# A change to a kernel

A Trainium2 kernel in raw Bass. Each change is traced through the code before it is run; then its result is given, and at the end why.

## The inputs

From the reference program:

~~~python
D_MODEL = 1024
BATCH = 1
SEQ = 512
DEPTH = 1
CHUNK = 64
MEM_LEN = 256
EPS = 1e-6
S5_WIDTH = D_MODEL // 2
S5_GROUP_DIM = 16
S5_GROUPS = S5_WIDTH // S5_GROUP_DIM
S5_STATE = 64
SGU_WIDTH = D_MODEL // 2
SGU_GROUPS = 4
SGU_GROUP_DIM = SGU_WIDTH // SGU_GROUPS
SGU_BLOCK = 2 * CHUNK
XA_HEADS = 4
XA_HEAD_DIM = 128
XA_WIDTH = XA_HEADS * XA_HEAD_DIM
N_BRANCHES = 3
D_FF = -(-8 * D_MODEL // (3 * 256)) * 256
SPLITS = (S5_WIDTH, S5_WIDTH + SGU_WIDTH, S5_WIDTH + 2 * SGU_WIDTH,
          S5_WIDTH + 2 * SGU_WIDTH + XA_WIDTH)
IN_WIDTH = S5_WIDTH + 2 * SGU_WIDTH + XA_WIDTH + N_BRANCHES * D_MODEL
kernel_name = "hybrid_s5_gmlp_memxattn_block"
~~~

The reference program's inputs, by name, type and shape:

~~~text
x: float32 [1, 512, 1024]
mem: float32 [1, 256, 1024]
g_mix: float32 [1, 1024]
w_in: float32 [1, 1024, 5120]
b_gate: float32 [1, 3072]
a_re: float32 [1, 32, 64]
a_im: float32 [1, 32, 64]
log_dt: float32 [1, 32]
bm_re: float32 [1, 32, 64, 16]
bm_im: float32 [1, 32, 64, 16]
cm_re: float32 [1, 32, 16, 64]
cm_im: float32 [1, 32, 16, 64]
d_skip: float32 [1, 512]
w_glu: float32 [1, 512, 512]
b_glu: float32 [1, 512]
g_sgu: float32 [1, 512]
beta_sgu: float32 [1, 512]
w_s: float32 [1, 4, 128, 128]
b_s: float32 [1, 4, 128]
g_mem: float32 [1, 1024]
w_kv: float32 [1, 1024, 1024]
w_a_out: float32 [1, 512, 1024]
w_b_out: float32 [1, 512, 1024]
w_c_out: float32 [1, 512, 1024]
w_out: float32 [1, 1024, 1024]
g_ffn: float32 [1, 1024]
w_gate: float32 [1, 1024, 2816]
w_up: float32 [1, 1024, 2816]
w_down: float32 [1, 2816, 1024]
g_final: float32 [1024]
~~~

## The kernel

This version passes the check below. Parts that the changes do not touch are left out, as marked.

~~~python
from contextlib import ExitStack
import concourse.bass as bass
import numpy as np
from concourse import mybir
P = 128
D = 1024
T = 512
M = 256
KD = D // P
WB = 512
KB = WB // P
FF = 2816
KF = FF // P
HEADS = 4
EPS = 1e-6
SCALE = 128.0 ** -0.5
TILE = 1024
BLOCKS = 16
ROUND = 4
ROUNDS = BLOCKS // ROUND
L = 4
NC = T // L
CH = 32
T_ZA, T_ZV = 0, 4
T_QK = 8
T_VU = 16
T_J1 = 24
T_J2 = T_J1 + 6 * 4
T_GLU = T_J2 + 2
T_WO = T_J2 + 14
T_FF = T_WO + KD
T_DN = T_FF + 4 * (KF // 2)
TILES = T_DN + KF
WARM_UP = 24
RAW = 2
NS = 2
C_GMIX, C_GMEM, C_GFFN, C_GFIN = 0, 8, 16, 24
C_BGATE = 32
C_BGLU = C_BGATE + 24
C_ID = C_BGLU + 4
C_ARE = C_ID + P
C_AIM, C_LDT = C_ARE + 16, C_ARE + 32
PADDED = BLOCKS + ROUND
C_BRE = C_ARE + 48
C_BIM = C_BRE + 16 * PADDED
C_CRE = C_BIM + 16 * PADDED
C_CIM = C_CRE + 256
C_D = C_CIM + 256
N_SMALL = C_D + 16
TWO_PI = 2 * np.pi
ROUNDER = 12582912.0
PI_HI = 6.28125
PI_MID = float(np.float32(round((TWO_PI - PI_HI) * 2 ** 20) / 2 ** 20))
PI_LO = float(np.float32(TWO_PI - PI_HI - PI_MID))
HALF_PI = float(np.float32(np.pi / 2))
SIN_MAX = 3.1415925
def build(nc, xt_d, mem_d, small_d, sgu_d, w_d, out_d):
    F = mybir.dt.float32
    R = mybir.dt.float32r
    ACT = mybir.ActivationFunctionType
    ALU = mybir.AluOpType
    AX = mybir.AxisListType.X
    ds = bass.ds
    with ExitStack() as ctx:
        def sem(name):
            return ctx.enter_context(nc.semaphore(name))
        base = (nc.sbuf_base + 63) // 64 * 64
        def at(name, off, shape, dt=F):
            return nc.alloc_sbuf_tensor_at(name, shape, dt, offset=off)
        o_raw = base
        o_hi = o_raw + RAW * 4096
        o_lo = o_hi + NS * 4096
        o_x = o_lo + NS * 4096
        o_h = o_x + 16384
        o_a = o_h + 32768
        o_b = o_a + 16384
        o_c = o_b + 32768
        o_u = o_c + 32768
        o_e = o_u + 8192
        o_f = o_e + 16384
        o_g = o_f + 8192
        o_s = o_g + 6144
        o_d = o_s + (N_SMALL * 4 + 63) // 64 * 64
        raw = at("raw", o_raw, [P, RAW, TILE])
        w_hi = at("w_hi", o_hi, [P, NS, TILE], R)
        w_lo = at("w_lo", o_lo, [P, NS, TILE], R)
        xT = at("xT", o_x, [P, KD, T])
        h_hi = at("h_hi", o_h, [P, KD, T], R)
        h_lo = at("h_lo", o_h + 16384, [P, KD, T], R)
        osq = at("osq", o_h, [P, KD, T])
        osum = at("osum", o_h + 16384, [P, 2, T])
        spread = at("spread", o_h + 20480, [P, 4, P])
        last_hi = at("last_hi", o_h + 22528, [P, TILE], R)
        last_lo = at("last_lo", o_h + 26624, [P, TILE], R)
        memf = at("memf", o_a, [P, KD, M])
        qT = at("qT", o_a, [P, HEADS, T])
        kT = at("kT", o_a + 8192, [P, HEADS, M])
        vM = at("vM", o_a + 12288, [P, 2, WB])
        mgf = at("mgf", o_a, [P, KD, T])
        vtok = at("vtok", o_b, [P, 4, WB])
        ug = at("ug", o_b + 8192, [P, KB, T])
        sgu = at("sgu", o_b + 16384, [P, 4, WB])
        prob = at("prob", o_b + 24576, [P, 8, M])
        bb_tmp = at("bb_tmp", o_b + 24576, [P, 4, BLOCKS, 16])
        ba = [at(f"ba{i}", o_b + 2048 * i, [P, ROUND, L, CH]) for i in range(2)]
        gt = [at(f"gt{i}", o_b + 4096 + 2048 * i, [P, ROUND, P]) for i in range(2)]
        ca = [at(f"ca{i}", o_b + 8192 + 4096 * i, [P, ROUND, L + 1, CH]) for i in range(2)]
        toep = at("toep", o_b + 16384, [P, ROUND, P])
        uc = at("uc", o_b + 18432, [P, ROUND, NC])
        rot = [at(f"rot{i}", o_b + 20480 + 2048 * i, [P, ROUND, NC]) for i in range(4)]
        st = [at(f"st{i}", o_b + 28672 + 2048 * i, [P, ROUND, NC]) for i in range(2)]
        ya_hi = at("ya_hi", o_b, [P, KB, T], R)
        ya_lo = at("ya_lo", o_b + 8192, [P, KB, T], R)
        y2f = at("y2f", o_b + 16384, [P, 2, T])
        mg_hi = at("mg_hi", o_b, [P, KD, T], R)
        mg_lo = at("mg_lo", o_b + 16384, [P, KD, T], R)
        m_hi = at("m_hi", o_c, [P, KD, M], R)
        m_lo = at("m_lo", o_c + 8192, [P, KD, M], R)
        yb_hi = at("yb_hi", o_c, [P, KB, T], R)
        yb_lo = at("yb_lo", o_c + 8192, [P, KB, T], R)
        y2_hi = at("y2_hi", o_c, [P, KB, T], R)
        y2_lo = at("y2_lo", o_c + 8192, [P, KB, T], R)
        tab_tmp = at("tab_tmp", o_c + 16384, [P, 4, BLOCKS, NC // 2])
        o_hiT = at("o_hiT", o_c + 16384, [P, HEADS, T], R)
        o_loT = at("o_loT", o_c + 24576, [P, HEADS, T], R)
        uT = at("uT", o_u, [P, KB, T])
        act_hi = at("act_hi", o_a, [P, KF, T], R)
        act_lo = at("act_lo", o_a + KF * T * 4, [P, KF, T], R)
        assert o_a + 2 * KF * T * 4 == o_e
        cosT = at("cosT", o_e, [P, BLOCKS, NC])
        sinT = at("sinT", o_e + 8192, [P, BLOCKS, NC])
        silu = at("silu", o_e, [P, 2, T])
        actf = at("actf", o_e + 4096, [P, 2, T])
        zg = at("zg", o_e, [P, 4, T])
        std = at("std", o_e + 10240, [P, T])
        mstd = at("mstd", o_f, [P, M])
        mrstd = at("mrstd", o_f + 1024, [P, M])
        pT = at("pT", o_f, [P, 2, 2, T])
        yaf = at("yaf", o_f, [P, KB, T])
        mf = at("mf", o_f, [P, 2, T])
        sq = at("sq", o_g, [P, 2, T])
        sqsum = at("sqsum", o_g + 4096, [P, T])
        th = at("th", o_g, [P, 2, T])
        prod = at("prod", o_g + 4096, [P, T])
        small = at("small", o_s, [P, N_SMALL])
        s5p = at("s5p", o_d, [P, 20, PADDED])
        o_d2 = o_d + 1600
        ones = at("ones", o_d2, [P, P])
        rstd = at("rstd", o_d2 + 512, [P, T])
        o_d3 = o_d2 + 2560
        (eps, hbias, stats, mv, vrs, vstd, smx, snm, ssum, srec, tstd, trstd, mtstd, mtrstd) = (
            at(n, o_d3 + 128 * i, shape) for i, (n, shape) in enumerate((
                ("eps", [P, 1]), ("hbias", [P, 28]), ("stats", [P, 4, 6]), ("mv", [P, 4, 2]), ("vrs", [P, 4]),
                ("vstd", [P, 4]), ("smx", [P, 16]), ("snm", [P, 16]), ("ssum", [P, 16]), ("srec", [P, 16]),
                ("tstd", [P, 4]), ("trstd", [P, 4]), ("mtstd", [P, 2]), ("mtrstd", [P, 2]))))
        assert o_d3 + 128 * 14 <= nc.sbuf_usable_end, o_d3 + 128 * 14 - nc.sbuf_usable_end
        bank = [ctx.enter_context(nc.psum_tensor(f"bank{i}", [P, T], F)) for i in range(8)]
        ident = small[:, C_ID:C_ID + P]
        def fv(t):
            return t.bitcast(F)
        def flat(ap):
            return ap.rearrange("p a b -> p (a b)")
        def sems(names):
            return [sem(n) for n in names.split()]
        raw_loaded = [sem(f"raw_loaded{i}") for i in range(RAW)]
        w_rounded, w_ready, w_half = sems("w_rounded w_ready w_half")
        w_used = sem("w_used")
        x_loaded = [sem(f"x_loaded{i}") for i in range(4)]
        vec_loaded, small_loaded, mem_loaded, sgu_loaded = sems("vec_loaded small_loaded mem_loaded sgu_loaded")
        consts, wst_masked = sems("consts wst_masked")
        dve_step = sem("dve_step")
        norms = {n: dict(zip(("sq", "sum", "ssq", "std", "hi", "lo"),
                             sems(" ".join(f"{n}_{k}" for k in ("sq", "sum", "ssq", "std", "hi", "lo")))))
                 for n in ("x", "m", "f")}
        tok_ssq, tok_std, rstd_ready, mrstd_ready = sems("tok_ssq tok_std rstd_ready mrstd_ready")
        za_taken, zv_taken, zq_taken, k_taken, v_taken, zu_scaled, zu_ready = sems(
            "za_taken zv_taken zq_taken k_taken v_taken zu_scaled zu_ready")
        var_ready, vstd_ready, vln_ready = sems("var_ready vstd_ready vln_ready")
        sgu_done, sgu_taken, yb_f, yb_hi_s, yb_lo_s = sems("sgu_done sgu_taken yb_f yb_hi_s yb_lo_s")
        sc_done, mx_ready, exp_done, p_ready = sems("sc_done mx_ready exp_done p_ready")
        pt_done, pt_act, pt_dve, pv_done, o_hi_s, o_lo_s = sems("pt_done pt_act pt_dve pv_done o_hi_s o_lo_s")
        dt_ready, ang_ready, trig_ready = sems("dt_ready ang_ready trig_ready")
        j1_g, j1_th, j1_merge = sems("j1_g j1_th j1_merge")
        uc_ready, bc_ready, gt_done, gt_ready, vin_done, st_ready, y_done, y_taken = sems(
            "uc_ready bc_ready gt_done gt_ready vin_done st_ready y_done y_taken")
        ya_hi_s, ya_lo_s, glu_th, y2_f, y2_hi_s, y2_lo_s = sems("ya_hi_s ya_lo_s glu_th y2_f y2_hi_s y2_lo_s")
        j2_g, j2_th, j2_prod, j2_m, j2_hi, j2_lo = sems("j2_g j2_th j2_prod j2_m j2_hi j2_lo")
        x1_ready = sem("x1_ready")
        ff_g, ff_u, ff_silu, ff_act, ff_hi, ff_lo = sems("ff_g ff_u ff_silu ff_act ff_hi ff_lo")
        dn_part, part_taken = sems("dn_part part_taken")
        dn_done, x2_ready, x2_sq, sum_dve, sum_pool, xg_ready = sems(
            "dn_done x2_ready x2_sq sum_dve sum_pool xg_ready")
        o_ssq, o_std, diag_ready, o_wide, o_rstd = sems("o_ssq o_std diag_ready o_wide o_rstd")
        out_dve, out_pool, out_stored = sems("out_dve out_pool out_stored")
        OUT_DVE, OUT_POOL = range(0, 6), range(6, KD)
        HALF = T // 2
        HALVES = (slice(0, HALF), slice(HALF, T))
        def before(eng, *sems):
            for x in sems:
                eng.drain().then_inc(x, 1)
        SCORE_BANK, PT_BANK = (0, 2, 0, 0), (2, 2, 0, 2)
        SGU_BANK = (6, 7, 0, 1)
        J2_TILE = [T_J2 + t for t in (0, 1, 4, 5, 8, 9, 10, 11)]
        J2_OUT = [T_J2 + t for t in (6, 7, 12, 13)]
        WIDE_BANKS = ((1, 2), (3, 4))
        Y_BANK, G_BANK = (2, 3, 6, 7), (0, 1, 4, 5)
        class Steps:
            def __init__(self, eng, s):
                self.eng, self.s, self.base, self.n = eng, s, 0, 0
            def go(self, ins):
                ins.then_inc(self.s, 1)
                self.n += 1
            def wait(self):
                self.eng.wait_ge(self.s, self.base + self.n)
            def link(self, ins):
                self.go(ins)
                self.wait()
            def enter(self, i, per):
                self.outer, self.per = self.base + self.n, per
                self.base, self.n = self.base + self.n + i * per, 0
            def leave(self, count):
                assert self.n == self.per, self.n
                self.base, self.n = self.outer + count * self.per, 0
        block = ctx.enter_context(nc.Block())
        @block.sync
        def _(sp):
            def load_weights(s, t, tile):
                sp.dma_start(raw[:, s, :], tile).then_inc(raw_loaded[s], 16)
            def load_x(i):
                sp.dma_start(xT[:, 2 * i:2 * i + 2, :], xt_d[:, 2 * i:2 * i + 2, :]).then_inc(x_loaded[i], 16)
            sp.dma_start(small[:, 0:C_ARE], small_d[:, 0:C_ARE]).then_inc(vec_loaded, 16)
            load_x(0)
            load_weights(0, 0, w_d[0, :, :])
            load_x(1)
            load_x(2)
            load_x(3)
            load_weights(1, 1, w_d[1, :, :])
            def next_weights(t):
                sp.wait_ge(w_ready, t + 1 - RAW)
                load_weights(t % RAW, t, w_d[t, :, :])
            next_weights(2)
            sp.dma_start(memf[:, :, :], mem_d).then_inc(mem_loaded, 16)
            next_weights(3)
            sp.dma_start(small[:, C_ARE:N_SMALL], small_d[:, C_ARE:N_SMALL]).then_inc(small_loaded, 16)
            next_weights(4)
            sp.dma_start(sgu[:, :, :], sgu_d).then_inc(sgu_loaded, 16)
            next_weights(5)
            with nc.sync.Fori(3, TILES // RAW) as i:
                for s in range(RAW):
                    sp.wait_ge(w_ready, i * RAW + (s + 1 - RAW))
                    load_weights(s, i * RAW + s, w_d[ds(i * RAW + s, 1), :, :].rearrange("a p n -> p (a n)"))
            for h, tokens in enumerate(HALVES):
                for k in (0, 1, 6, 2, 3, 7, 4, 5):
                    if k in OUT_DVE:
                        sp.wait_ge(out_dve, len(OUT_DVE) * h + k + 1)
                    else:
                        sp.wait_ge(out_pool, len(OUT_POOL) * h + k - OUT_POOL[0] + 1)
                    sp.dma_start(out_d[k, :, tokens], xT[:, k, tokens]).then_inc(out_stored, 16)
            sp.wait_ge(out_stored, 2 * 16 * KD)
        @block.gpsimd
        def _(pool):
            nc.gpsimd.memset(ones[:, :], 1.0)
            nc.gpsimd.memset(eps[:, :], EPS).then_inc(consts, 1)
            def low_weights(s, t):
                pool.wait_ge(w_rounded, t + 1)
                nc.gpsimd.tensor_tensor(w_lo[:, s, :], raw[:, s, :], fv(w_hi[:, s, :]),
                                        ALU.subtract).then_inc(w_ready, 1)
            def low_weights_in_halves(s, t):
                pool.wait_ge(w_rounded, t + 1)
                for j, done in enumerate((w_half, w_ready)):
                    c = slice(j * TILE // 2, (j + 1) * TILE // 2)
                    nc.gpsimd.tensor_tensor(w_lo[:, s, c], raw[:, s, c], fv(w_hi[:, s, c]),
                                            ALU.subtract).then_inc(done, 1)
            for t in range(NS):
                low_weights_in_halves(t, t)
            with nc.gpsimd.Fori(1, T_QK // NS) as i:
                for s in range(NS):
                    low_weights(s, i * NS + s)
            pool.wait_ge(sgu_loaded, 16)
            wst = sgu[:, 3, :].rearrange("p (g t) -> p g t", g=4)
            nc.gpsimd.affine_select(out=wst, in_=wst, pattern=[[0, 4], [1, P]], compare_op=ALU.is_ge,
                                    fill=0.0, base=0, channel_multiplier=-1).then_inc(wst_masked, 1)
            with nc.gpsimd.Fori(T_QK // NS, T_J1 // NS) as i:
                for s in range(NS):
                    low_weights_in_halves(s, i * NS + s)
            with nc.gpsimd.Fori(T_J1 // NS, TILES // NS - 1) as i:
                for s in range(NS):
                    low_weights(s, i * NS + s)
            low_weights(0, TILES - 2)
            pool.wait_ge(w_rounded, TILES)
            nc.gpsimd.tensor_tensor(last_lo[:, :], raw[:, 1, :], fv(last_hi[:, :]), ALU.subtract).then_inc(w_ready, 1)
            def sum_odd(h, tokens):
                pool.wait_ge(x2_sq, KD * h + 4)
                nc.gpsimd.tensor_tensor(osum[:, 1, tokens], osq[:, 1, tokens], osq[:, 3, tokens], ALU.add
                                        ).then_inc(sum_pool, 1)
                pool.wait_ge(x2_sq, KD * h + 6)
                pool.wait_ge(sum_pool, 2 * h + 1)
                nc.gpsimd.tensor_tensor(osum[:, 1, tokens], osum[:, 1, tokens], osq[:, 5, tokens], ALU.add
                                        ).then_inc(sum_pool, 1)
            def scale_out(h, tokens):
                pool.wait_ge(o_rstd, h + 1)
                for k in OUT_POOL:
                    pool.wait_ge(xg_ready, len(OUT_POOL) * h + k - OUT_POOL[0] + 1)
                    nc.gpsimd.tensor_tensor(xT[:, k, tokens], xT[:, k, tokens], rstd[:, tokens], ALU.mult
                                            ).then_inc(out_pool, 1)
            for step in (sum_odd, scale_out):
                for h, tokens in enumerate(HALVES):
                    step(h, tokens)
        @block.scalar
        def _(act):
            def round_weights(t, m=0, per=0):
                slot = t % NS
                act.wait_ge(raw_loaded[slot], 16 * (per // 2) * m + 16 * (t // 2 + 1))
                if t >= NS:
                    act.wait_ge(w_used, per * m + (t + 1 - NS))
                nc.scalar.activation(w_hi[:, slot, :], raw[:, slot, :], ACT.Copy).then_inc(w_rounded, 1)
            def square(s, src, k, width):
                if k >= 2:
                    act.wait_ge(s["sum"], k - 1)
                nc.scalar.activation(sq[:, k % 2, 0:width], src, ACT.Square).then_inc(s["sq"], 1)
            def root(out, src):
                return nc.scalar.activation(out, src, ACT.Sqrt, bias=eps[:, 0:1], scale=1.0 / D)
            def round_tile(s, dst, src, gain, k):
                nc.scalar.activation(dst[:, k, :], src[:, k, :], ACT.Copy,
                                     scale=small[:, gain + k:gain + k + 1]).then_inc(s["hi"], 1)
            act.wait_ge(consts, 1)
            nc.scalar.activation(tstd[:, 0:1], ones[:, 0:1], ACT.Copy)
            act.wait_ge(vec_loaded, 16)
            for k in range(KD):
                if k % 2 == 0:
# ... lines 331 to 334 left out
            for k in range(KD):
                square(norms["x"], xT[:, k, :], k, T)
                if k == 3:
                    round_weights(T_ZA + 2)
            act.wait_ge(mem_loaded, 16)
            for k in range(KD):
                round_tile(norms["m"], m_hi, memf, C_GMEM, k)
# ... lines 342 to 348 left out
            act.wait_ge(tok_ssq, 1)
            root(tstd[:, :], bank[6][:, 0:4]).then_inc(tok_std, 1)
            round_weights(T_ZV)
            act.wait_ge(norms["m"]["ssq"], 1)
# ... lines 353 to 355 left out
            round_weights(T_ZV + 1)
            act.wait_ge(small_loaded, 16)
            nc.scalar.activation(s5p[:, 0, 0:16], small[:, C_LDT:C_LDT + 16], ACT.Exp).then_inc(dt_ready, 1)
            round_weights(T_ZV + 2)
# ... lines 360 to 368 left out
            for c in range(4):
                nc.scalar.activation(vtok[:, c, :], bank[4 + c][:, :], ACT.Gelu_apprx_tanh,
                                     scale=trstd[:, c:c + 1]).then_inc(zv_taken, 1)
            for t in range(2, 6):
                round_weights(T_QK + t)
            act.wait_ge(var_ready, 4)
            nc.scalar.activation(vstd[:, :], mv[:, :, 1], ACT.Sqrt, bias=eps[:, 0:1]).then_inc(vstd_ready, 1)
            for t in range(6, 10):
                round_weights(T_QK + t)
            def softmax_exp(h):
                for tt in range(4):
                    act.wait_ge(mx_ready, 2 * h + tt // 2 + 1)
                    if h >= 2:
                        act.wait_ge(pt_done, h - 1)
                    i = 4 * h + tt
                    b = SCORE_BANK[h] + tt // 2
                    nc.scalar.activation(prob[:, i % 8, :], bank[b][:, (tt % 2) * M:(tt % 2 + 1) * M], ACT.Exp,
                                         bias=snm[:, i:i + 1], scale=SCALE, accum_out=ssum[:, i:i + 1]
                                         ).then_inc(exp_done, 1)
            def gelu_u(c):
                act.wait_ge(zu_scaled, c + 1)
                nc.scalar.activation(ug[:, c, :], ug[:, c, :], ACT.Gelu_apprx_tanh).then_inc(zu_ready, 1)
            def take_pt(h):
                act.wait_ge(pt_done, h + 1)
                if h >= 2:
                    act.wait_ge(pv_done, h - 1)
                nc.scalar.activation(pT[:, h % 2, 0, :], bank[PT_BANK[h]][:, :], ACT.Copy).then_inc(pt_act, 1)
            def round_o(h):
                act.wait_ge(pv_done, h + 1)
                nc.scalar.activation(o_hiT[:, h, :], bank[4 + h % 2][:, :], ACT.Copy).then_inc(o_hi_s, 1)
            def round_yb(g):
                act.wait_ge(yb_f, g + 1)
                nc.scalar.activation(yb_hi[:, g, :], ug[:, g, :], ACT.Copy).then_inc(yb_hi_s, 1)
            softmax_exp(0)
            softmax_exp(1)
# ... lines 404 to 430 left out
            def half_tanh(buf, src, bias):
                return nc.scalar.activation(buf, src, ACT.Tanh, bias=bias, scale=0.5)
            def gate(n, m, done, col):
                act.wait_ge(j1_g, 4 * m + (done + 1))
                half_tanh(th[:, n, :], th[:, n, :], hbias[:, ds(2 * m + (col + n), 1)]).then_inc(j1_th, 1)
            with nc.scalar.Fori(0, ROUNDS) as m:
                for n in range(2):
                    round_weights(T_J1 + 2 + n, m, 6)
# ... lines 439 to 441 left out
                for q in range(ROUND):
                    for j in range(L):
                        src = uT[32 * q:32 * q + 32, ds(m, 1), :].rearrange("p a (c j) -> p (a c) j", j=L)
                        ins = nc.scalar.activation(uc[32 * j:32 * j + 32, q, :], src[:, :, j], ACT.Copy)
                ins.then_inc(uc_ready, 1)
                for j in range(4, 7):
# ... lines 448 to 460 left out
            for c in range(KB):
                nc.scalar.activation(ya_hi[:, c, :], yaf[:, c, :], ACT.Copy).then_inc(ya_hi_s, 1)
            def gate0(g):
                act.wait_ge(j2_g, g + 1)
                half_tanh(zg[:, g % 4, :], zg[:, g % 4, :], hbias[:, g:g + 1]).then_inc(j2_th, 1)
            def round_merged(g):
                act.wait_ge(j2_m, g + 1)
                nc.scalar.activation(mg_hi[:, g, :], mf[:, g % 2, :], ACT.Copy).then_inc(j2_hi, 1)
            for n in range(2):
                round_weights(T_J2 + 2 + n)
                gate0(n)
            for t in range(2):
# ... lines 473 to 478 left out
                for c in (2 * t, 2 * t + 1):
                    act.wait_ge(y2_f, c + 1)
                    nc.scalar.activation(y2_hi[:, c, :], y2f[:, c % 2, :], ACT.Copy).then_inc(y2_hi_s, 1)
            for n in range(2):
                round_weights(T_J2 + 6 + n)
                gate0(2 + n)
            for g in (0, 2):
                round_weights(T_J2 + 8 + g // 2)
                round_merged(g)
                round_merged(g + 1)
            for n in range(4):
                round_weights(T_J2 + 10 + n)
                gate0(4 + n)
            for g in (4, 6):
                round_weights(T_WO + g // 2 - 2)
                round_merged(g)
                round_merged(g + 1)
            s = norms["f"]
            for k in range(KD):
                round_weights(T_WO + k + 2)
                act.wait_ge(x1_ready, k + 5)
                round_tile(s, h_hi, xT, C_GFFN, k)
                act.wait_ge(s["sum"], max(k, 1))
                nc.scalar.activation(sq[:, k % 2, :], xT[:, k, :], ACT.Square).then_inc(s["sq"], 1)
            round_weights(T_FF + 2)
            act.wait_ge(s["ssq"], 1)
            root(std[:, :], bank[4][:, :]).then_inc(s["std"], 1)
            with nc.scalar.Fori(0, KF // 2) as i:
                def round_hidden(n):
                    act.wait_ge(ff_act, 2 * i + (n + 1))
                    nc.scalar.activation(act_hi[:, ds(2 * i + n, 1), :], actf[:, n:n + 1, :], ACT.Copy
                                         ).then_inc(ff_hi, 1)
                round_weights(T_FF + 3, i, 4)
                round_weights(T_FF + 4, i, 4)
                for n in range(2):
                    act.wait_ge(ff_g, 2 * i + (n + 2))
                    nc.scalar.activation(silu[:, n, :], silu[:, n, :], ACT.Silu).then_inc(ff_silu, 1)
                round_hidden(0)
                round_weights(T_FF + 5, i, 4)
                round_hidden(1)
                round_weights(T_FF + 6, i, 4)
            with nc.scalar.Fori(0, KF // 2 - 2) as i:
                for j in range(2):
                    round_weights(T_DN + 3 + j, i, 2)
            act.wait_ge(raw_loaded[1], 16 * (TILES // 2))
            nc.scalar.activation(last_hi[:, :], raw[:, 1, :], ACT.Copy).then_inc(w_rounded, 1)
            def square_x2(h, k):
                act.wait_ge(x2_ready, KD * h + k + 1)
                nc.scalar.activation(osq[:, k, HALVES[h]], xT[:, k, HALVES[h]], ACT.Square).then_inc(x2_sq, 1)
            def times_gain(h):
                for k in OUT_POOL:
                    act.wait_ge(x2_sq, KD * h + k + 1)
                    nc.scalar.activation(xT[:, k, HALVES[h]], xT[:, k, HALVES[h]], ACT.Copy,
                                         scale=small[:, C_GFIN + k:C_GFIN + k + 1]).then_inc(xg_ready, 1)
            def last_root(h):
                act.wait_ge(o_ssq, h + 1)
                root(tstd[:, 2 * h:2 * h + 2], bank[0][:, 0:2]).then_inc(o_std, 1)
            def take_wide(h):
                act.wait_ge(o_wide, 2 * h + 2)
                nc.scalar.activation(rstd[:, HALVES[h]], bank[WIDE_BANKS[h][1]][:, 0:HALF], ACT.Copy
                                     ).then_inc(o_rstd, 1)
            for k in range(KD):
                square_x2(0, k)
            times_gain(0)
            for k in range(KD):
                square_x2(1, k)
                if k == 3:
                    last_root(0)
            times_gain(1)
            take_wide(0)
            last_root(1)
            take_wide(1)
        @block.vector
        def _(dve):
            V = nc.vector
            steps = Steps(dve, dve_step)
            go, link = steps.go, steps.link
            def tt(out, a, b, op):
                return V.tensor_tensor(out, a, b, op)
            def add_square(s, k, width, value):
                dve.wait_ge(s["sq"], value)
                if k == 0:
                    V.tensor_copy(sqsum[:, 0:width], sq[:, 0, 0:width]).then_inc(s["sum"], 1)
                else:
                    dve.wait_ge(s["sum"], k)
                    tt(sqsum[:, 0:width], sqsum[:, 0:width], sq[:, k % 2, 0:width], ALU.add).then_inc(s["sum"], 1)
            def low_tile(s, hi, lo, src, gain, k):
                dve.wait_ge(s["hi"], k + 1)
                V.scalar_tensor_tensor(lo[:, k, :], src[:, k, :], small[:, gain + k:gain + k + 1], fv(hi[:, k, :]),
                                       ALU.mult, ALU.subtract).then_inc(s["lo"], 1)
            dve.wait_ge(vec_loaded, 16)
            for k in range(KD):
                if k % 2 == 0:
                    dve.wait_ge(x_loaded[k // 2], 16)
                low_tile(norms["x"], h_hi, h_lo, xT, C_GMIX, k)
            for k in range(KD):
                add_square(norms["x"], k, T, k + 1)
            dve.wait_ge(mem_loaded, 16)
            for k in range(KD):
                low_tile(norms["m"], m_hi, m_lo, memf, C_GMEM, k)
# ... lines 579 to 584 left out
            dve.wait_ge(tok_std, 1)
            V.reciprocal(trstd[:, :], tstd[:, :]).then_inc(rstd_ready, 1)
            for c in range(3):
                dve.wait_ge(w_used, T_ZA + c + 1)
# ... lines 589 to 597 left out
            are, aim = small[:, C_ARE:C_ARE + 16], small[:, C_AIM:C_AIM + 16]
            dve.wait_ge(small_loaded, 16)
            go(V.memset(s5p[:, 8:10, BLOCKS:PADDED], 0.0))
            dve.wait_ge(dt_ready, 1)
            go(tt(XR, are, DT, ALU.mult))
            link(tt(TH, aim, DT, ALU.mult))
            link(V.tensor_scalar(T0, TH, 1.0 / TWO_PI, ROUNDER, ALU.mult, ALU.add))
            link(V.tensor_scalar(T1, T0, ROUNDER, None, ALU.subtract))
            link(V.scalar_tensor_tensor(T0, T1, -PI_HI, TH, ALU.mult, ALU.add))
            link(V.scalar_tensor_tensor(T2, T1, -PI_MID, T0, ALU.mult, ALU.add))
            link(V.scalar_tensor_tensor(T0, T1, -PI_LO, T2, ALU.mult, ALU.add))
            link(V.tensor_scalar(RR, T0, SIN_MAX, -SIN_MAX, ALU.min, ALU.max))
            link(V.tensor_scalar(T1, RR, -1.0, None, ALU.mult))
            link(tt(T2, T1, RR, ALU.max))
            V.tensor_scalar(RC, T2, -1.0, HALF_PI, ALU.mult, ALU.add).then_inc(ang_ready, 1)
# ... lines 613 to 617 left out
            steps.wait()
            go(V.tensor_scalar(T2, ARE, -1.0, None, ALU.add))
            link(tt(T3, T0, T1, ALU.add))
            link(V.reciprocal(T4, T3))
# ... lines 622 to 628 left out
            steps.wait()
            link(tt(T3, T0, T1, ALU.subtract))
            link(tt(FIM, T3, T4, ALU.mult))
            def wide(v, n):
                return v.unsqueeze(2).to_broadcast([P, BLOCKS, n])
# ... lines 634 to 639 left out
            steps.wait()
            go(tt(bre, bb_tmp[:, 0, :, :], bb_tmp[:, 1, :, :], ALU.subtract))
            go(tt(bim, bb_tmp[:, 2, :, :], bb_tmp[:, 3, :, :], ALU.add))
            cim = small[:, C_CIM:C_CIM + 256]
            link(V.tensor_scalar(cim, cim, -1.0, None, ALU.mult))
            link(tt(T0, MAG, MAG, ALU.mult))
            link(tt(M4, T0, T0, ALU.mult))
            def turn_squared(re, im, rs, is_):
                go(tt(T0, rs, rs, ALU.mult))
                go(tt(T1, is_, is_, ALU.mult))
                go(V.scalar_tensor_tensor(T2, rs, 2.0, is_, ALU.mult, ALU.mult))
                steps.wait()
                go(tt(re, T0, T1, ALU.subtract))
                link(V.tensor_copy(im, T2))
            turn_squared(ER, EI, CS, SN)
# ... lines 655 to 658 left out
            while n < NC:
# ... lines 660 to 664 left out
                steps.wait()
                go(tt(cosT[:, :, n:2 * n], q[0], q[1], ALU.subtract))
                link(tt(sinT[:, :, n:2 * n], q[2], q[3], ALU.add))
                n *= 2
# ... lines 669 to 675 left out
            link(V.reciprocal(vrs[:, :], vstd[:, :]))
            dve.wait_ge(sgu_loaded, 16)
            for c in range(4):
                link(V.tensor_scalar(vtok[:, c, :], vtok[:, c, :], mv[:, c, 0:1], vrs[:, c:c + 1],
                                     ALU.subtract, ALU.mult))
                link(tt(vtok[:, c, :], vtok[:, c, :], sgu[:, 0, :], ALU.mult))
                tt(vtok[:, c, :], vtok[:, c, :], sgu[:, 1, :], ALU.add).then_inc(vln_ready, 1)
# ... lines 683 to 688 left out
            def head_max(h):
                for half in range(2):
                    i = 4 * h + 2 * half
                    dve.wait_ge(sc_done, 2 * h + half + 1)
                    b = SCORE_BANK[h] + half
                    link(V.tensor_reduce(smx[:, i:i + 2], bank[b][:, :].rearrange("p (a m) -> p a m", m=M),
                                         AX, ALU.max))
                    V.tensor_scalar(snm[:, i:i + 2], smx[:, i:i + 2], -SCALE, None, ALU.mult
                                    ).then_inc(mx_ready, 1)
            def head_scale(h):
                dve.wait_ge(exp_done, 4 * h + 4)
                link(V.reciprocal(srec[:, 4 * h:4 * h + 4], ssum[:, 4 * h:4 * h + 4]))
                for t4 in range(4):
                    i = 4 * h + t4
                    V.tensor_scalar(prob[:, i % 8, :], prob[:, i % 8, :], srec[:, i:i + 1], None, ALU.mult
                                    ).then_inc(p_ready, 1)
            def take_pt(h):
                dve.wait_ge(pt_done, h + 1)
                if h >= 2:
                    dve.wait_ge(pv_done, h - 1)
                V.tensor_copy(pT[:, h % 2, 1, :], bank[PT_BANK[h] + 1][:, :]).then_inc(pt_dve, 1)
            def low_o(h):
                dve.wait_ge(o_hi_s, h + 1)
                tt(o_loT[:, h, :], bank[4 + h % 2][:, :], fv(o_hiT[:, h, :]), ALU.subtract).then_inc(o_lo_s, 1)
            def scale_u(c):
                dve.wait_ge(w_used, T_VU + 2 * c + 2)
                tt(ug[:, c, :], bank[6 + c % 2][:, :], rstd[:, :], ALU.mult).then_inc(zu_scaled, 1)
            def gated(g):
                dve.wait_ge(sgu_done, g + 1)
                b = SGU_BANK[g]
                bias = sgu[:, 2, g * P:(g + 1) * P].unsqueeze(1).to_broadcast([P, 4, P])
                tt(prod[:, :].rearrange("p (b t) -> p b t", b=4), bank[b][:, :].rearrange("p (b t) -> p b t", b=4),
                   bias, ALU.add).then_inc(sgu_taken, 1)
                dve.wait_ge(sgu_taken, g + 1)
                dve.wait_ge(zu_ready, g + 1)
                tt(ug[:, g, :], prod[:, :], ug[:, g, :], ALU.mult).then_inc(yb_f, 1)
                dve.wait_ge(yb_f, g + 1)
            def low_yb(g):
                dve.wait_ge(yb_hi_s, g + 1)
                tt(yb_lo[:, g, :], ug[:, g, :], fv(yb_hi[:, g, :]), ALU.subtract).then_inc(yb_lo_s, 1)
            head_max(0)
            head_max(1)
# ... lines 731 to 741 left out
            for c in range(2):
                V.tensor_scalar(vM[:, c, :], bank[4 + c][:, :], mtrstd[:, c:c + 1], None, ALU.mult
                                ).then_inc(v_taken, 1)
            scale_u(3)
# ... lines 746 to 765 left out
            def b_powers(b0):
# ... lines 767 to 773 left out
                for j in range(L - 2, -1, -1):
# ... lines 775 to 778 left out
                    steps.wait()
                    go(tt(ba[0][:, :, j, :], q[0], q[1], ALU.subtract))
                    link(tt(ba[1][:, :, j, :], q[2], q[3], ALU.add))
            def decay_of(b0):
                return (*(s5p[:, i, :][:, ds(b0, 4)].unsqueeze(2).to_broadcast([P, ROUND, CH]) for i in (8, 9)),
                        [rot[j][:, :, 0:CH] for j in range(4)])
            b_powers(0)
            def blk(v, m):
                return v[:, ds(4 * m, 4)]
            with nc.vector.Fori(0, ROUNDS) as m:
                steps.enter(m, 75)
                dve.wait_ge(y_done, m + 1)
# ... lines 791 to 797 left out
                for j in range(1, L + 1):
# ... lines 799 to 803 left out
                    go(tt(ca[0][:, :, j, :], q[0], q[1], ALU.add))
                    ins = tt(ca[1][:, :, j, :], q[2], q[3], ALU.subtract)
                    if j < L:
                        link(ins)
                    else:
                        ins.then_inc(bc_ready, 1)
                def scale_gate(n, idx):
                    dve.wait_ge(w_used, 6 * m + (T_J1 + (0, 1, 3, 4)[idx] + 1))
                    dve.wait_ge(j1_merge, 4 * m + (1 if idx < 2 else idx))
                    tt(th[:, n, :], bank[n][:, :], rstd[:, :], ALU.mult).then_inc(j1_g, 1)
                scale_gate(0, 0)
                scale_gate(1, 1)
                def merge(first, n):
                    val = 4 * m + ((0 if first else 2) + n + 1)
                    dve.wait_ge(w_used, 6 * m + (T_J1 + (3 if first else 6)))
                    dve.wait_ge(j1_th, val)
                    dst = mgf[:, ds(2 * m + n, 1), :].rearrange("p a t -> p (a t)")
                    if first:
                        V.scalar_tensor_tensor(dst, th[:, n, :], 1.0, bank[2 + n][:, :], ALU.add, ALU.mult
                                               ).then_inc(j1_merge, 1)
                    else:
                        V.scalar_tensor_tensor(prod[:, :], th[:, n, :], 1.0, bank[2 + n][:, :], ALU.add,
                                               ALU.mult).then_inc(j1_merge, 1)
# ... lines 827 to 878 left out
            def scale_gate0(g):
                dve.wait_ge(w_used, J2_TILE[g] + 1)
                if g >= 4:
                    dve.wait_ge(j2_prod, g - 3)
                tt(zg[:, g % 4, :], bank[G_BANK[g % 4]][:, :], rstd[:, :], ALU.mult).then_inc(j2_g, 1)
            def merge0(g):
                dve.wait_ge(w_used, J2_OUT[g // 2] + 1)
                dve.wait_ge(j2_th, g + 1)
                if g:
                    dve.wait_ge(j2_m, g)
                V.scalar_tensor_tensor(prod[:, :], zg[:, g % 4, :], 1.0, bank[Y_BANK[g % 4]][:, :],
                                       ALU.add, ALU.mult).then_inc(j2_prod, 1)
                dve.wait_ge(j2_prod, g + 1)
                if g >= 2:
                    dve.wait_ge(j2_lo, g - 1)
                V.scalar_tensor_tensor(mf[:, g % 2, :], prod[:, :], 0.5, mgf[:, g, :], ALU.mult, ALU.add
                                       ).then_inc(j2_m, 1)
            def low_merged(g):
                dve.wait_ge(j2_hi, g + 1)
                tt(mg_lo[:, g, :], mf[:, g % 2, :], fv(mg_hi[:, g, :]), ALU.subtract).then_inc(j2_lo, 1)
            scale_gate0(0)
            for c in range(KB):
                dve.wait_ge(ya_hi_s, c + 1)
                tt(ya_lo[:, c, :], yaf[:, c, :], fv(ya_hi[:, c, :]), ALU.subtract).then_inc(ya_lo_s, 1)
            scale_gate0(1)
            for t in range(2):
# ... lines 905 to 910 left out
                for c in (2 * t, 2 * t + 1):
                    dve.wait_ge(y2_hi_s, c + 1)
                    tt(y2_lo[:, c, :], y2f[:, c % 2, :], fv(y2_hi[:, c, :]), ALU.subtract).then_inc(y2_lo_s, 1)
            dve.wait_ge(y2_lo_s, KB)
            for h4 in (0, 4):
# ... lines 916 to 927 left out
            with nc.vector.Fori(0, 2) as i:
                for c in range(4):
# ... lines 930 to 934 left out
                    V.scalar_tensor_tensor(h_lo[:, ds(4 * i + c, 1), :].rearrange("p a t -> p (a t)"), xi,
                                           small[:, ds(4 * i + (C_GFFN + c), 1)],
                                           fv(h_hi[:, ds(4 * i + c, 1), :]).rearrange("p a t -> p (a t)"),
                                           ALU.mult, ALU.subtract).then_inc(s["lo"], 1)
                    dve.wait_ge(s["sq"], 4 * i + (c + 1))
                    dve.wait_ge(s["sum"], 4 * i + (c + 1))
# ... lines 941 to 946 left out
            with nc.vector.Fori(0, KF // 2) as i:
# ... lines 948 to 957 left out
                for n in range(2):
                    dve.wait_ge(ff_hi, 2 * i + (n + 1))
                    tt(act_lo[:, ds(2 * i + n, 1), :], actf[:, n:n + 1, :], fv(act_hi[:, ds(2 * i + n, 1), :]),
                       ALU.subtract).then_inc(ff_lo, 1)
            def add_x1(h, k):
                tokens = HALVES[h]
                dve.wait_ge(dn_done, KD * h + k + 1)
                tt(xT[:, k, tokens], bank[k][:, tokens], xT[:, k, tokens], ALU.add).then_inc(x2_ready, 1)
                if k in (3, 5, 7):
                    dve.wait_ge(x2_sq, KD * h + k)
                    if k > 3:
                        dve.wait_ge(sum_dve, 3 * h + k // 2 - 1)
                    tt(osum[:, 0, tokens], osq[:, 0, tokens] if k == 3 else osum[:, 0, tokens],
                       osq[:, k - 1, tokens], ALU.add).then_inc(sum_dve, 1)
            def spread_root(h):
                dve.wait_ge(o_std, h + 1)
                c = slice(2 * h, 2 * h + 2)
                link(V.reciprocal(trstd[:, c], tstd[:, c]))
                tt(spread[:, c, :], ident.unsqueeze(1).to_broadcast([P, 2, P]),
                   trstd[:, c].unsqueeze(2).to_broadcast([P, 2, P]), ALU.mult).then_inc(diag_ready, 1)
            def scale_out(h, tiles):
                dve.wait_ge(o_wide, 2 * h + 1)
                for k in tiles:
                    V.scalar_tensor_tensor(xT[:, k, HALVES[h]], xT[:, k, HALVES[h]],
                                           small[:, C_GFIN + k:C_GFIN + k + 1], bank[WIDE_BANKS[h][0]][:, 0:HALF],
                                           ALU.mult, ALU.mult).then_inc(out_dve, 1)
            for k in range(KD):
                if k < KD - 1:
                    dve.wait_ge(dn_part, k + 1)
                else:
                    dve.wait_ge(w_used, T_DN + KF - 2)
                tt(xT[:, k, :], bank[k][:, :], xT[:, k, :], ALU.add).then_inc(part_taken, 1)
            dve.wait_ge(part_taken, KD)
# ... lines 991 to 1002 left out
        def _(pe):
            mm = nc.tensor.matmul
            def product(out, a, b, first, last):
                mm(out, a[0], b[0], start=first, stop=False)
                mm(out, a[0], b[1], start=False, stop=False)
                return mm(out, a[1], b[0], start=False, stop=last)
            def weight(slot, k, c0, n, width):
                lo = k * width + c0
                return w_hi[:, slot % NS, lo:lo + n], w_lo[:, slot % NS, lo:lo + n]
            def pair(hi, lo, k):
                return hi[:, k, :], lo[:, k, :]
            def column_tile(out, slot, x, kn, c0=0, width=P):
                for k in range(kn):
                    ins = product(out, weight(slot, k, c0, P, width), x(k), k == 0, k == kn - 1)
                return ins
            def tile_ready(t):
                pe.wait_ge(w_ready, t + 1)
            def h(k):
                return pair(h_hi, h_lo, k)
            def column_tile_in_halves(t, out, x):
                pe.wait_ge(w_half, t + 1 if t < NS else t - T_QK + NS + 1)
                for k in range(KD):
                    if k == KD // 2:
                        tile_ready(t)
                    ins = product(out, weight(t, k, 0, P, P), x(k), k == 0, k == KD - 1)
                return ins
            def square_sum(s, b, width, count):
                pe.wait_ge(s["sum"], count)
                mm(bank[b][:, 0:width], ones[:, :], sqsum[:, 0:width], start=True, stop=True).then_inc(s["ssq"], 1)
            def token_sum(n):
                for t in range(n):
                    ins = mm(bank[6][:, t:t + 1], sqsum[:, t * P:(t + 1) * P], ones[:, 0:1], start=True, stop=True)
                ins.then_inc(tok_ssq, 1)
            def h_when_ready(k):
                pe.wait_ge(norms["x"]["lo"], k + 1)
                return h(k)
# ... lines 1039 to 1070 left out
            def scores(head):
                for half in range(2):
                    b = SCORE_BANK[head] + half
                    for j in range(2):
                        t0 = (2 * half + j) * P
                        ins = mm(bank[b][:, j * M:(j + 1) * M], qT[:, head, t0:t0 + P], kT[:, head, :],
                                 start=True, stop=True)
                    ins.then_inc(sc_done, 1)
            def transposes(head):
                pe.wait_ge(p_ready, 4 * head + 4)
                for half in range(2):
                    b = PT_BANK[head] + half
                    for t in range(4):
                        ins = nc.tensor.transpose(bank[b][:, t * P:(t + 1) * P],
                                                  prob[:, (4 * head + t) % 8, half * P:(half + 1) * P], ident)
                ins.then_inc(pt_done, 1)
            def values(head):
                pe.wait_ge(pt_act, head + 1)
                pe.wait_ge(pt_dve, head + 1)
                for half in range(2):
                    ins = mm(bank[4 + head % 2][:, :], vM[:, half, head * P:(head + 1) * P], pT[:, head % 2, half, :],
                             start=half == 0, stop=half == 1)
                ins.then_inc(pv_done, 1)
            def value_weights(t):
                tile = T_VU + 2 * t
                pe.wait_ge(w_half, tile - T_QK + NS + 1)
                for j in range(2):
                    if j == 1:
                        tile_ready(tile)
                    k = 2 * t + j
                    for c in range(2):
                        ins = product(bank[4 + c][:, :], [x[:, c * P:(c + 1) * P] for x in pair(m_hi, m_lo, k)],
                                      weight(0, j, 0, WB, WB), k == 0, k == KD - 1)
                ins.then_inc(w_used, 1)
            def zu(c):
                if c >= 2:
                    pe.wait_ge(zu_scaled, c - 1)
                column_tile_in_halves(T_VU + 2 * c + 1, bank[6 + c % 2][:, :], h).then_inc(w_used, 1)
# ... lines 1109 to 1153 left out
            with nc.tensor.Fori(0, ROUNDS) as m:
                def gate(j, b, free):
                    pe.wait_ge(w_ready, 6 * m + (T_J1 + j + 1))
                    pe.wait_ge(j1_g, 4 * m + free)
                    column_tile(bank[b][:, :], j, h, KD).then_inc(w_used, 1)
                def outs(j0, hi, lo, ready, free):
                    pe.wait_ge(w_ready, 6 * m + (T_J1 + j0 + 1))
                    for n in range(2):
                        pe.wait_ge(j1_merge, 4 * m + free[n])
                        pe.wait_ge(ready, HEADS)
                        ins = column_tile(bank[2 + n][:, :], j0, lambda k: pair(hi, lo, k), KB, n * P, 2 * P)
                    ins.then_inc(w_used, 1)
# ... lines 1166 to 1196 left out
            def gate0(g):
                tile_ready(J2_TILE[g])
                if g >= 4:
                    pe.wait_ge(j2_g, g - 3)
                column_tile(bank[G_BANK[g % 4]][:, :], J2_TILE[g] % NS, h, KD).then_inc(w_used, 1)
# ... lines 1202 to 1225 left out
            with nc.tensor.Fori(0, 2) as i:
                def merged(k):
                    pe.wait_ge(j2_lo, k + 1)
                    return pair(mg_hi, mg_lo, k)
                for c in range(4):
                    pe.wait_ge(x1_ready, 4 * i + (c + 1))
                    pe.wait_ge(w_ready, 4 * i + (T_WO + c + 1))
                    column_tile(bank[c][:, :], c, merged if c == 0 else lambda k: pair(mg_hi, mg_lo, k), KD
                                ).then_inc(w_used, 1)
            def feed(i, g, free):
                for n in range(2):
                    pe.wait_ge(free, 2 * i + 1)
                    pe.wait_ge(w_ready, 4 * i + (T_FF + 2 * g + n + 1))
                    column_tile(bank[2 * g + n][:, :], n, h, KD).then_inc(w_used, 1)
            for n in range(2):
# ... lines 1241 to 1250 left out
            def down(slot, n, x, first, last):
                return product(bank[n][:, :], weight(slot, 0, n * P, P, 0), x, first, last)
            for k in range(2):
                tile_ready(T_DN + k)
                for n in (4, 5, 6, 7, 0, 1, 2, 3):
                    if k == 0 and n == 0:
                        pe.wait_ge(ff_g, KF + 1)
                        pe.wait_ge(ff_u, KF + 1)
                    pe.wait_ge(ff_lo, k + 2)
                    ins = down(k, n, pair(act_hi, act_lo, k), k == 0, False)
                ins.then_inc(w_used, 1)
            pe.wait_ge(ff_lo, KF - 1)
            with nc.tensor.Fori(1, KF // 2 - 2) as i:
                for j in range(2):
                    pe.wait_ge(w_ready, 2 * i + (T_DN + j + 1))
                    x = [a[:, ds(2 * i + j, 1), :].rearrange("p a t -> p (a t)") for a in (act_hi, act_lo)]
                    for n in range(KD):
# ... lines 1268 to 1276 left out
            def last_products(h, n):
                cols = slice(n * P, (n + 1) * P)
                weights = ((w_hi[:, 0, cols], w_lo[:, 0, cols]), (last_hi[:, cols], last_lo[:, cols]))
                for k, w in zip((KF - 2, KF - 1), weights):
                    x = act_hi[:, k, HALVES[h]], act_lo[:, k, HALVES[h]]
                    ins = product(bank[n][:, HALVES[h]], w, x, k == KF - 2, k == KF - 1)
                ins.then_inc(dn_done, 1)
            def last_sum(h):
                pe.wait_ge(sum_dve, 3 * h + 3)
                pe.wait_ge(sum_pool, 2 * h + 2)
                pe.wait_ge(x2_sq, KD * h + KD)
                sums = (osum[:, 0, HALVES[h]], osum[:, 1, HALVES[h]], osq[:, KD - 1, HALVES[h]])
                for t in range(HALF // P):
                    for i, x in enumerate(sums):
                        ins = mm(bank[0][:, t:t + 1], x[:, t * P:(t + 1) * P], ones[:, 0:1],
                                 start=i == 0, stop=i == len(sums) - 1)
                ins.then_inc(o_ssq, 1)
            def widen(h):
                pe.wait_ge(diag_ready, h + 1)
                for b in WIDE_BANKS[h]:
                    mm(bank[b][:, 0:HALF], ones[:, :], flat(spread[:, 2 * h:2 * h + 2, :]), start=True, stop=True
                       ).then_inc(o_wide, 1)
            pe.wait_ge(ff_lo, KF + 1)
            tile_ready(TILES - 1)
            for n in range(KD):
# ... lines 1302 to 1318 left out
    def columns(w, c, n=1):
        part = w[:, c * P:(c + n) * P].reshape(-1, P, n * P)
        tiles.append(part.transpose(1, 0, 2).reshape(P, TILE))
    def rows(w, k, n=1):
        tiles.append(w[k * P:(k + n) * P].reshape(n, P, -1).transpose(1, 0, 2).reshape(P, TILE))
# ... lines 1324 to 1357 left out
def kernel(**inputs):
# ... lines 1359 to 1361 left out
    def feature_major(x, n):
        return np.ascontiguousarray(x.reshape(n, KD, P).transpose(2, 1, 0))
    def states(v):
        return v.reshape(BLOCKS, P).T
    def vector(v):
        return v.reshape(-1, P).T
    def b_rows(v):
        return v.reshape(BLOCKS, P, 16).transpose(1, 0, 2).reshape(P, 256)
    def c_rows(v):
        return b_rows(v.transpose(0, 2, 1))
    def padded(v):
        return np.pad(v, ((0, 0), (0, 16 * ROUND)))
    skip = np.tile(a["d_skip"][0].reshape(BLOCKS, CH).T, (L, 1))
# ... lines 1375 to 1391 left out
    args = [nc.dram_tensor(n, x.shape, mybir.dt.from_np(x.dtype), kind="ExternalInput").ap()
            for n, x in arrays.items()]
    out = nc.dram_tensor("out_dram", (KD, P, T), mybir.dt.float32, kind="ExternalOutput").ap()
# ... lines 1395 to 1398 left out
~~~

## The check

Each version is built for the chip and then run in the instruction-level simulator with its race detector on. The run must end, and the outputs must be finite and agree with the reference within bounds. A version can fail by a data race, a semaphore race, a deadlock, NaN or inf, wrong values, a read of memory that it has not written, or a refusal by the build. The simulator fills memory that was never written with NaN and refuses most reads of bytes that still belong to an earlier tile. The race detector takes semaphore waits and drains, with what follows from them, as order. Queue order serves between TensorE's matmuls and transposes, except in the row-tile case below; on another engine it does not order a compute instruction's write after an earlier compute instruction's read, whatever the distance. It also counts as data races, when nothing orders them, two engines on one PSUM bank and 32-partition quadrant, reads included; two matmuls from different row tiles of one tiling mode into one bank and quadrant; and two Pool instructions in which different Q7 cores both read or both write the same 16 partitions, the cores being counted from each operand's start partition. A wait on an engine's compute instruction covers its earlier compute instructions. Most reads of SBUF or PSUM bytes last written under another tensor's name are refused, padding included.

## Change 1, to the kernel above

~~~diff
--- before.py
+++ after.py
@@ -90,6 +90,7 @@
         osq = at("osq", o_h, [P, KD, T])
         osum = at("osum", o_h + 16384, [P, 2, T])
         spread = at("spread", o_h + 20480, [P, 4, P])
+        last_raw = at("last_raw", o_h, [P, TILE])
         last_hi = at("last_hi", o_h + 22528, [P, TILE], R)
         last_lo = at("last_lo", o_h + 26624, [P, TILE], R)
         memf = at("memf", o_a, [P, KD, M])
@@ -245,10 +246,13 @@
             next_weights(4)
             sp.dma_start(sgu[:, :, :], sgu_d).then_inc(sgu_loaded, 16)
             next_weights(5)
-            with nc.sync.Fori(3, TILES // RAW) as i:
+            with nc.sync.Fori(3, TILES // RAW - 1) as i:
                 for s in range(RAW):
                     sp.wait_ge(w_ready, i * RAW + (s + 1 - RAW))
                     load_weights(s, i * RAW + s, w_d[ds(i * RAW + s, 1), :, :].rearrange("a p n -> p (a n)"))
+            next_weights(TILES - 2)
+            sp.wait_ge(w_used, T_DN)
+            sp.dma_start(last_raw[:, :], w_d[TILES - 1, :, :]).then_inc(raw_loaded[1], 16)
             for h, tokens in enumerate(HALVES):
                 for k in (0, 1, 6, 2, 3, 7, 4, 5):
                     if k in OUT_DVE:
@@ -261,8 +265,8 @@
         def _(pool):
             nc.gpsimd.memset(ones[:, :], 1.0)
             nc.gpsimd.memset(eps[:, :], EPS).then_inc(consts, 1)
-            def low_weights(s, t):
-                pool.wait_ge(w_rounded, t + 1)
+            def low_weights(s, t, rounded=None):
+                pool.wait_ge(w_rounded, t + 1 if rounded is None else rounded)
                 nc.gpsimd.tensor_tensor(w_lo[:, s, :], raw[:, s, :], fv(w_hi[:, s, :]),
                                         ALU.subtract).then_inc(w_ready, 1)
             def low_weights_in_halves(s, t):
@@ -286,9 +290,10 @@
             with nc.gpsimd.Fori(T_J1 // NS, TILES // NS - 1) as i:
                 for s in range(NS):
                     low_weights(s, i * NS + s)
-            low_weights(0, TILES - 2)
-            pool.wait_ge(w_rounded, TILES)
-            nc.gpsimd.tensor_tensor(last_lo[:, :], raw[:, 1, :], fv(last_hi[:, :]), ALU.subtract).then_inc(w_ready, 1)
+            pool.wait_ge(w_rounded, TILES - 1)
+            nc.gpsimd.tensor_tensor(last_lo[:, :], last_raw[:, :], fv(last_hi[:, :]), ALU.subtract
+                                    ).then_inc(w_ready, 1)
+            low_weights(0, TILES - 2, TILES)
             def sum_odd(h, tokens):
                 pool.wait_ge(x2_sq, KD * h + 4)
                 nc.gpsimd.tensor_tensor(osum[:, 1, tokens], osq[:, 1, tokens], osq[:, 3, tokens], ALU.add
@@ -517,11 +522,14 @@
                 round_weights(T_FF + 5, i, 4)
                 round_hidden(1)
                 round_weights(T_FF + 6, i, 4)
-            with nc.scalar.Fori(0, KF // 2 - 2) as i:
+            with nc.scalar.Fori(0, KF // 2 - 3) as i:
                 for j in range(2):
                     round_weights(T_DN + 3 + j, i, 2)
+            round_weights(T_DN + KF - 3)
             act.wait_ge(raw_loaded[1], 16 * (TILES // 2))
-            nc.scalar.activation(last_hi[:, :], raw[:, 1, :], ACT.Copy).then_inc(w_rounded, 1)
+            nc.scalar.activation(last_hi[:, :], last_raw[:, :], ACT.Copy).then_inc(w_rounded, 1)
+            round_weights(T_DN + KF - 2)
+            nc.scalar.activation(tstd[:, :], trstd[:, :], ACT.Sqrt)
             def square_x2(h, k):
                 act.wait_ge(x2_ready, KD * h + k + 1)
                 nc.scalar.activation(osq[:, k, HALVES[h]], xT[:, k, HALVES[h]], ACT.Square).then_inc(x2_sq, 1)
~~~

### Trace

1. The hunks, in order.
 - Allocation: `last_raw` at `o_h`, [P, 1024] fp32, 4096 bytes. It overlays `h_hi[:, 0:2, :]` and `osq[:, 0:2, :]`.
 - SP: the load loop ends one trip earlier. `next_weights(TILES - 2)` is issued alone, then there is a wait on `w_used`, and the last tile goes into `last_raw`, incrementing `raw_loaded[1]`.
 - Pool helper: `low_weights` takes an optional `w_rounded` value.
 - Pool tail: `last_lo` is now computed before the low part of tile `TILES - 2`.
 - ACT: the rounding loop is one trip shorter. Then come tile `T_DN + KF - 3`, `last_hi` from `last_raw`, tile `T_DN + KF - 2`, and a new Sqrt from `trstd` into `tstd`.

2. Constants: T_J1 = 24, T_J2 = 48, T_WO = 62, T_FF = 70, T_DN = 70 + 44 = 114, TILES = 136. Tiles 134 and 135 are the last two. `last_raw` lies inside the existing `o_h` region (32768 bytes), so it adds no space. It spans o_h to o_h + 4096, clear of `last_hi` at 22528, `last_lo` at 26624 and `spread` at 20480.

3. Are the old bytes under `last_raw` dead when the DMA writes? Tiles up to 113 are the last to use `h`: `feed` reads `h` and ends at tile T_DN - 1 = 113. SP has `sp.wait_ge(w_used, T_DN)`, i.e. 114. With one `w_used` increment per tile, this follows the matmuls of tiles 0..113. The ids used elsewhere agree: DVE waits `w_used` ≥ T_DN + KF - 2 = 134 after tile 133. DVE's own reads of `h_hi` made `h_lo`, and PE waited for those. The h overlay closes.

4. Is `osq` written over `last_raw` too early? `square_x2(0, 0)` waits `x2_ready` ≥ 1. That comes from `add_x1`, after `dn_done`, after PE's `tile_ready(TILES - 1)`, i.e. `w_ready` ≥ 136. Pool increments to 135 with `last_lo` and to 136 with tile 134, so Pool's read of `last_raw` precedes it. ACT's own read precedes Pool's wait on `w_rounded`. That chain is complete, even though ACT queue order alone would not serve.

5. ACT counts. `Fori(0, 8)` rounds T_DN + 3 + 2i + j: 117, 118 on the first trip, 123, 124 at i = 3, and 131, 132 on the last. `round_weights(133)` uses slot 1 and waits `raw_loaded[1]` ≥ 16 * (66 + 1) = 1072 and `w_used` ≥ 132. `w_rounded` becomes 134. Then `last_hi` waits `raw_loaded[1]` ≥ 16 * 68 = 1088 and gives 135. `round_weights(134)` uses slot 0, waits `raw_loaded[0]` ≥ 1088 and `w_used` ≥ 133, and gives 136.

6. Pool counts. The loop `Fori(12, 67)` handles 24..133. Then it waits `w_rounded` ≥ 135, reads `last_raw` and `last_hi`, and `w_ready` becomes 135. `low_weights(0, 134, 136)` waits for 136, and `w_ready` becomes 136. PE takes both tiles in `last_products` behind 136, so the swapped order misleads no printed PE wait. Lines 1268 to 1276 are left out; DVE's wait on 134 uses places tiles 132 and 133 there.

7. Is there a cycle? SP issues tile 134 after `w_ready` ≥ 133, which needs tile 132 processed. It then needs `w_used` ≥ 114, which needs nothing from tile 134 or 135. ACT's `last_hi` needs the last load, already issuable. `round_weights(134)` needs `w_used` 133, from tile 132. No cycle appears.

8. SP order on `raw_loaded[1]`. Last loop trip, i = 66: s = 0 waits `w_ready` ≥ 131 and loads tile 132 with `raw_loaded[0]`; s = 1 waits `w_ready` ≥ 132 and loads tile 133 into `raw[:, 1, :]` with `raw_loaded[1]`, taking it from 1056 to 1072. Next, `next_weights(134)` waits `w_ready` ≥ 133, meaning Pool has finished tile 132. Then `w_used` ≥ 114. Then the `last_raw` load, taking `raw_loaded[1]` from 1072 to 1088.

9. Must tile 133's DMA be complete when the last load is issued? `w_ready` = 133 is raised by tile 132's subtraction. That follows ACT's rounding of tile 132, which waits only on `raw_loaded[0]` ≥ 16 * 67 and `w_used` ≥ 131. Neither depends on the arrival of tile 133. `w_used` ≥ 114 is still weaker. Nothing else stands between the two loads. So tile 133's load and the `last_raw` load can be in flight together, both incrementing `raw_loaded[1]`.

10. Does the queue give the order instead? The Trainium skill's page on DMA bandwidth and descriptors says that completion is not FIFO per issuing engine, and that with two DMAs in flight on one semaphore a wait for the first can pass on increments of the second. ACT's wait `raw_loaded[1]` ≥ 1072, for tile 133, can thus be filled partly by the `last_raw` engines, before tile 133 has landed. In the old code the load of tile 135 waited `w_ready` ≥ 134, i.e. tile 133 consumed, which kept a single load per semaphore in flight. The change removes exactly that wait: the destination no longer needs it, but the shared semaphore does.

11. Earlier trips keep the protection: at i = 3, tile 7's load waits `w_ready` ≥ 6, so tile 5 on the same semaphore is consumed. Tile 134 waits 133, so tile 132 on `raw_loaded[0]` is consumed. Only the last pair is exposed. The wait for 1088 needs both loads whole and is sound.

12. The added Sqrt reads `trstd`, fully written by DVE's reciprocal and used by ACT as a scale earlier. It writes `tstd`, whose earlier reader was that reciprocal. Later `last_root` rewrites `tstd` after `o_ssq`, which follows `x2_sq` from later ACT instructions; DVE's rewrite of `trstd` follows `o_std`. Operands are SBUF and [P, 4], legal for ACT. This access is ordered and its values are finite.

13. Weighing. Overlay, counts, tail order and Sqrt hold. The one fault is the pair of unordered DMA increments on `raw_loaded[1]` against ACT's wait for 1072. It is structural, with no wait on any path separating the loads. The possible stale read of `raw[:, 1, :]` is its consequence, so a semaphore race is the report expected first, with a data race on that slot as the lesser alternative.

Verdict before the run: it fails with a semaphore race (chance of passing: 6 in 100).

### Result

The version failed with a semaphore race.

~~~text
SemaphoreRace: SP (I-184) increments semaphore 101:raw_loaded1 from 1072 to 1088 and is not ordered after Activation (I-1043)'s wait for it >= 1072, which can be met by SP (I-178) (incremented it to 1072) and also by this update: on hardware the wait may pass after either.
~~~

## Trying a fix

Steps 9 and 10 found it: SP's I-184 is the `last_raw` load, 1072 to 1088 on `raw_loaded1`; I-178 is tile 133's load; I-1043 is ACT's wait in `round_weights(T_DN + KF - 3)`. The last load needs its own semaphore, which keeps its early issue.

~~~diff
--- before.py
+++ after.py
@@ -167,4 +167,5 @@
         w_rounded, w_ready, w_half = sems("w_rounded w_ready w_half")
         w_used = sem("w_used")
+        last_loaded = sem("last_loaded")
         x_loaded = [sem(f"x_loaded{i}") for i in range(4)]
         vec_loaded, small_loaded, mem_loaded, sgu_loaded = sems("vec_loaded small_loaded mem_loaded sgu_loaded")
@@ -253,5 +254,5 @@
             next_weights(TILES - 2)
             sp.wait_ge(w_used, T_DN)
-            sp.dma_start(last_raw[:, :], w_d[TILES - 1, :, :]).then_inc(raw_loaded[1], 16)
+            sp.dma_start(last_raw[:, :], w_d[TILES - 1, :, :]).then_inc(last_loaded, 16)
             for h, tokens in enumerate(HALVES):
                 for k in (0, 1, 6, 2, 3, 7, 4, 5):
@@ -527,5 +528,5 @@
                     round_weights(T_DN + 3 + j, i, 2)
             round_weights(T_DN + KF - 3)
-            act.wait_ge(raw_loaded[1], 16 * (TILES // 2))
+            act.wait_ge(last_loaded, 16)
             nc.scalar.activation(last_hi[:, :], last_raw[:, :], ACT.Copy).then_inc(w_rounded, 1)
             round_weights(T_DN + KF - 2)
~~~

`raw_loaded[1]` now ends at 1072, so only tile 133's load can fill the wait for 1072. `last_loaded` has one DMA and one wait for 16, and the overlay's order through `w_used` >= 114 is unchanged. One more semaphore keeps the printed allocations below the 256 on the core, of which some are reserved. A hidden fault could still lie in the swapped tail or the added Sqrt, but the recounted `w_rounded` and `w_ready` values and the `o_ssq` order make that unlikely. Chance of passing: 92 in 100.

The patched version passed the check.

The run confirms that a semaphore of its own for the `last_raw` load removes the reported race; the patched version was not run on a chip. The patch cures the fault and adds no wait: the load is still issued after `w_used` ≥ 114, and the overlay, the swapped tail and the added Sqrt all stay. It costs one more semaphore. Apart from the first load on each semaphore, which has none before it, the other printed loads on `raw_loaded` keep their `w_ready` waits, so no other place needs mending.

## Why change 1 failed

The deciding rule is in both the message and the Trainium skill's page on DMA bandwidth and descriptors: two DMAs in flight on one semaphore can satisfy the first one's wait before its data has landed. Before the change, tile 135's load waited for `w_ready` ≥ 134, after tile 133 had been consumed. By that page a chip can be harmed too, as ACT may round stale bytes of `raw[:, 1, :]`; not run on a chip.

The trace in hindsight. The forecast was right. Step 9 decided it, by showing that `w_ready` = 133 and `w_used` ≥ 114 say nothing about tile 133's arrival; step 10 added the completion rule and the lost wait for 134. The patched version keeps the overlay, the swapped tail order and the added Sqrt, so the check accepts the closings of steps 3, 4, 6, 7 and 12. Steps 3 and 6 relied partly on left-out PE lines: the calls of `feed`, and the use of tiles 132 and 133. For step 12 a printed wait puts the new Sqrt after the reciprocal: `gate0` in ACT waits for `j2_g`, which DVE raises later than that reciprocal.

To carry over. When a DMA is given a new destination so that it can start earlier, check whether the wait it drops also kept one load at a time on its completion semaphore; if so, and a wait still asks for the earlier load's count alone and not for the total of both, the load needs either its own semaphore or another wait that puts it after the earlier load has landed.
